# A change to a kernel

A Trainium2 kernel in raw Bass. Each change is traced through the code before it is run; then its result is given, and at the end why.

## The inputs

From the reference program:

~~~python
D_MODEL = 1024
BATCH = 1
SEQ = 256
DEPTH = 2
N_MIXERS = 2
N_RGLRU_LAYERS = (DEPTH + 1) // 2
N_DSA_LAYERS = DEPTH // 2
RMS_EPS = 1e-6
ROPE_THETA = 500000.0
LRU_W = D_MODEL
LRU_BLOCKS = 16
LRU_BW = LRU_W // LRU_BLOCKS
LRU_CONV = 4
LRU_C = 8.0
ATT_HEADS = 8
ATT_HD = 128
ATT_W = ATT_HEADS * ATT_HD
ATT_ROT = ATT_HD // 4
IDX_HEADS = 8
IDX_HD = 64
IDX_ROT = IDX_HD // 4
TOPK_MAX = 256
DSA_Q_BLOCK = 32
MEM_TOKENS = 256
MEM_HEADS = 4
MEM_HD = 128
MEM_W = MEM_HEADS * MEM_HD
D_FF = 2816
FFN_CONV = 3
LRU_IN_SIZES = (LRU_W, LRU_W, MEM_W)
DSA_IN_SIZES = (ATT_W, ATT_W, ATT_W, IDX_HEADS * IDX_HD, IDX_HD, IDX_HEADS, MEM_W)
LRU_IN = sum(LRU_IN_SIZES)
DSA_IN = sum(DSA_IN_SIZES)
kernel_name = "hybrid_rglru_dsa_memxattn_convffn"
~~~

The reference program's inputs, by name, type and shape:

~~~text
x: float32 [1, 256, 1024]
mem: float32 [1, 256, 1024]
positions: int32 [1, 256]
norm_mix: float32 [2, 1024]
norm_ffn: float32 [2, 1024]
mem_norm: float32 [1024]
final_norm: float32 [1024]
w_mem_kv: float32 [2, 1024, 1024]
w_ffn_up: float32 [2, 1024, 5632]
ffn_conv_w: float32 [2, 3, 5632]
ffn_conv_b: float32 [2, 5632]
w_ffn_down: float32 [2, 2816, 1024]
lru_w_in: float32 [1, 1024, 2560]
lru_conv_w: float32 [1, 4, 1024]
lru_conv_b: float32 [1, 1024]
lru_w_a: float32 [1, 16, 64, 64]
lru_b_a: float32 [1, 1024]
lru_w_x: float32 [1, 16, 64, 64]
lru_b_x: float32 [1, 1024]
lru_lambda: float32 [1, 1024]
lru_w_out: float32 [1, 1536, 1024]
dsa_w_in: float32 [1, 1024, 4168]
dsa_w_out: float32 [1, 1536, 1024]
~~~

## The kernel

This version passes the check below. Parts that the changes do not touch are left out, as marked.

~~~python
import math
from contextlib import ExitStack
import numpy as np
import concourse.bass as bass
from concourse import mybir
P = 128
S = 256
D = 1024
NT = S // P
KD = D // P
MEM_H, MEM_HD = 4, 128
MEM_W = MEM_H * MEM_HD
LRU_TAPS = 4
FF = 2816
FFN_TAPS = 3
AH, AD = 8, 128
AROT = AD // 4
IH, ID = 8, 64
IROT = ID // 4
TOPK = min(256, S // 4)
NPAIR = FF // (2 * P)
FC = 2 * FF // P
CAT = (D + MEM_W) // P
EPS = 1e-6
# ... lines 25 to 31 stand in the diff
FILL2_GROUPS = [("tok", "mv")]
L1_GROUPS = [("tok", "iq"), ("tok", "ikw"), ("chan", "mq0"), ("chan", "mq1"),
             ("tok", "v0"), ("tok", "q0"), ("tok", "k0"), ("tok", "q1"), ("tok", "k1"), ("tok", "v1")]
class Group:
    def __init__(self, kind, name, layer, unit, turn, chans, toks):
        self.kind, self.name, self.layer, self.unit, self.pair = kind, name, layer, unit, turn % 2
        self.units = 1 if kind == "chan" else 2
        self.before = chans if kind == "chan" else toks
        self.after = self.before + 2
def place_groups():
    unit, chans, toks, placed, starts = 0, 0, 0, {}, {}
    for key, layer, groups in (("l0", 0, L0_GROUPS), ("out0", 0, 6), ("fill1", 1, FILL1_GROUPS), ("ffn0", 0, 3 * NPAIR),
# ... lines 44 to 58 left out
GROUPS, START, U_END = place_groups()
U_OUT = (START["out0"], START["out1"])
U_FFN = (START["ffn0"], START["ffn1"])
RING = 3
C_MIX, C_FFN, C_MEM, C_LCW, C_LCB, C_BA, C_BX, C_LAM = 0, 16, 32, 40, 72, 80, 88, 96
C_MISC = 104
C_F = (C_FFN_W0, C_FFN_W1) = (C_MISC, C_MISC + (FFN_TAPS + 1) * FC)
NPRM = C_MISC + 2 * (FFN_TAPS + 1) * FC
def trunk(nc, x_in, mem_in, pos_in, norm_mix, norm_ffn, mem_norm, final_norm, w_mem_kv, w_ffn_up, ffn_conv_w,
# ... lines 68 to 72 left out
    with ExitStack() as ctx:
        def sb(name, shape, dt=fp32):
            return ctx.enter_context(nc.sbuf_tensor(name, shape, dt))
        def sem(name):
            return ctx.enter_context(nc.semaphore(name))
        w_raw = sb("w_raw", [P, RING, 2048])
        w_hi = sb("w_hi", [P, RING, 2048], f32r)
        w_lo = sb("w_lo", [P, RING, 2048], f32r)
        x = sb("x_res", [P, NT, D])
        hT = sb("hT", [P, KD, 2, S], f32r)
        memT = sb("memT", [P, KD, 2, S], f32r)
        cat = sb("cat", [P, CAT, 2, S], f32r)
        mkT = sb("mkT", [P, MEM_H, S])
        mv = sb("mv", [P, NT, MEM_W])
        mqT = sb("mqT", [P, MEM_H, S])
        ident = sb("ident", [P, P])
# ... lines 89 to 95 stand in the diff
        sp8 = sb("sp8", [P, 2, KD])
        smax = sb("smax", [P, 2, NT])
        nmax = sb("nmax", [P, 2, NT])
        ssum = sb("ssum", [P, 2, NT])
        rsum = sb("rsum", [P, 2, NT])
        scratch = sb("scratch", [P, 2048])
        arena = sb("arena", [P, 12 * 1024])
        xn = scratch[:, :].rearrange("p (t d) -> p t d", t=NT)
        prob = scratch[:, 0:1024].rearrange("p (b n) -> p b n", b=2)
        probT = scratch[:, 1024:1536]
        chan_low = scratch[:, 1536:2048].rearrange("p (e s) -> p e s", e=2)
        def part(kib, n, pattern=None, **dims):
            v = arena[:, kib * 256:kib * 256 + n]
            return v.rearrange(pattern, **dims) if pattern else v
        B = [part(8 * n, 2048, "p (c s) -> p c s", c=KD) for n in range(6)]
        xbT, xcT, rT, iT, gbT, tT = B
        w_bd = part(40, 2048, "p (w c n) -> p w c n", w=2, c=KD)
        rows = part(16, 640, "p (r c) -> p r c", r=5)
        junk = part(20, 1024)
        mem_tok = part(32, 2048, "p (t d) -> p t d", t=NT)
        inv_t = part(24, NT * 24, "p (t f) -> p t f", t=NT)
        ang = part(25, NT * 24, "p (t f) -> p t f", t=NT)
        turns = part(26, NT * 24, "p (t f) -> p t f", t=NT)
# ... lines 119 to 125 stand in the diff
        ffn_g = part(12, 512, "p (c s) -> p c s", c=2)
        ffn_p = part(14, 512, "p (c s) -> p c s", c=2)
        fill_low = part(20, 512, "p (e s) -> p e s", e=2)
        qk_tok = part(0, 4096, "p (t h d) -> p t h d", t=NT, h=2 * AH)
        v_tok = part(16, 2048, "p (t d) -> p t d", t=NT)
        qkT = part(24, 4096, "p (h s) -> p h s", h=2 * AH)
        ikT = part(28, 512, "p (e s) -> p e s", e=2)
        ikpad = part(30, 512, "p (t e d) -> p t e d", t=NT, e=2)
        iqT = part(32, 1024, "p (c s) -> p c s", c=4)
        iq_tok = part(36, 1024, "p (t h d) -> p t h d", t=NT, h=IH)
        score = part(40, 384)
        kbias = arena[:, 40 * 256 + 384:40 * 256 + 768]
        ikw_tok = part(43, 144, "p (t d) -> p t d", t=NT)
        top8 = arena[:, 43 * 256 + 144:43 * 256 + 160].rearrange("p (t d) -> p t d", t=NT)
        rope_t = part(44, 4 * 128 * NT // 2 * 2, "p (r n) -> p r n", r=4)
        fin_g = part(20, D)
        U = [ctx.enter_context(nc.psum_tensor(f"ps_u{n}", [P, 512], fp32)) for n in range(4)]
        A = [ctx.enter_context(nc.psum_tensor(f"ps_a{n}", [P, 512], fp32)) for n in range(4)]
        SCORES, TURNED, VALUES = U[0:2], U[2], U[3]
        x_in_s = [sem(f"x_loaded{t}") for t in range(NT)]
        mem_in_s, gain_in_s, rows_in_s, taps_in_s, pos_in_s, bd_in_s, fg_in_s = (
# ... lines 147 to 151 left out
        prm_t, prm_ready = sem("prm_transposed"), sem("prm_ready")
        chain = sem("dve_chain")
        lam_exp, lam_ready = sem("lam_exp"), sem("lam_ready")
        trig_args, trig_ready = sem("trig_args"), sem("trig_ready")
        sq_s, std_s, rstd_s, xn_ready = (sem(n) for n in ("squares", "std", "rstd", "xn_ready"))
        n_tr, n_hi, n_lo = sem("norm_transposed"), sem("norm_hi"), sem("norm_lo")
        tile_done, res_done = sem("tile_done"), sem("res_done")
        lowed, summed, copied = sem("chan_lowed"), sem("chan_summed"), sem("tok_copied")
        cv_tap, cv_acc, xc_ready = sem("conv_tap"), sem("conv_acc"), sem("xc_ready")
        gate_mm, gate_sig = sem("gate_mm"), sem("gate_sig")
        l_exp, l_tanh, l_ix, l_a2, l_gain2, l_sqrt, l_bt, l_h, l_gelu, l_y, l_yhi, l_ylo = (
            sem("lru_" + n) for n in ("exp", "tanh", "ix", "a2", "gain2", "sqrt", "bt", "h", "gelu", "y", "yhi", "ylo"))
        at_s, at_sc, at_max, at_nmax, at_exp, at_rs, at_p, at_t, at_pt, at_o, at_hi, at_lo = (
            sem("att_" + n) for n in ("s", "sc", "max", "nmax", "exp", "rsum", "p", "t", "pt", "o", "hi", "lo"))
        ik_zero, rope_i, ik_copied = sem("ik_zero"), sem("rope_i"), sem("ik_copied")
        ix_tr, ix_trc, ix_mm, ix_relu, ix_acc = (sem("idx_" + n) for n in ("tr", "trc", "mm", "relu", "acc"))
        causal_s, top_s, bias_s, bias_ready = sem("causal"), sem("top"), sem("bias"), sem("bias_ready")
# ... lines 169 to 207 left out
        def group(key, name):
            return next(g for g in GROUPS[key] if g.name == name)
        @block.sync
        def _(sp):
            def load(n, slot, k, c, src):
                if not isinstance(n, int) or n >= RING:
                    sp.wait_ge(lo_ready, n - (RING - 1))
                sp.dma_start(w_raw[:, slot, 0:k * c].rearrange("p (k c) -> p k c", k=k), src).then_inc(raw_in[slot], 16)
            x_v = x_in[0].rearrange("(t p) d -> p t d", p=P)
            for t in range(NT):
                sp.dma_start(x[:, t, :], x_v[:, t, :]).then_inc(x_in_s[t], 16)
            for n in range(2):
                load(n, n, *units[n])
            sp.dma_start(mem_tok[:, :, :], mem_in[0].rearrange("(t p) d -> p t d", p=P)).then_inc(mem_in_s, 16)
            load(2, 2, *units[2])
            for l in range(2):
                taps = ffn_conv_w[l].rearrange("k (r c) -> (k r) c", c=P)
                nw = FFN_TAPS * FC
                sp.dma_start(rows[:, 1 + 2 * l, :], taps[0:P]).then_inc(taps_in_s, 16)
# ... lines 227 to 234 stand in the diff
                for e in range(2):
                    sp.dma_start(w_bd[64 * e:64 * e + 64, w, :, 64 * e:64 * e + 64], two[e]).then_inc(bd_in_s, 16)
            def ffn_loads(l):
                first = U_FFN[l]
                def up(n, i, half, slot):
                    load(n, slot, 8, 256, w_ffn_up[l][:, ds(half * FF + i * 256, 256)].rearrange("(k p) c -> p k c", p=P))
                def down(n, i, slot):
                    load(n, slot, 2, 1024, w_ffn_down[l][ds(i * 256, 256), :].rearrange("(k p) c -> p k c", p=P))
                up(first, 0, 0, first % RING)
                up(first + 1, 0, 1, (first + 1) % RING)
                with sp.Fori(1, NPAIR) as i:
                    up(first - 1 + i * 3, i, 0, (first - 1) % RING)
                    up(first + i * 3, i, 1, first % RING)
                    down(first + 1 + i * 3, i - 1, (first + 1) % RING)
                down(first + 3 * NPAIR - 1, NPAIR - 1, (first + 3 * NPAIR - 1) % RING)
# ... lines 250 to 255 left out
            sp.dma_start(fin_g, final_norm.rearrange("(o d) -> o d", o=1).broadcast_to((P, D))).then_inc(fg_in_s, 16)
            out_v = out[0].rearrange("(t p) d -> p t d", p=P)
            for t in range(NT):
                sp.wait_ge(out_ready, t + 1)
                sp.dma_start(out_v[:, t, :], xn[:, t, :]).then_inc(out_s, 16)
            sp.wait_ge(out_s, 16 * NT)
        @block.gpsimd
        def _(pool):
            nc.gpsimd.memset(eps_t[:, :], EPS).then_inc(eps_ready, 1)
# ... lines 265 to 272 left out
            nc.gpsimd.memset(w_bd[:, :, :, :], 0.0).then_inc(bd_zero, 1)
# ... lines 274 to 277 left out
            for h in range(2):
                cs = slice(4 * h, 4 * h + 4)
                pool.wait_ge(gate_sig, 4 * h + 4)
                nc.gpsimd.tensor_tensor(iT[:, cs, :], iT[:, cs, :], xcT[:, cs, :], ALU.mult).then_inc(l_ix, 1)
            pool.wait_ge(unit_done, START["fill2"])
            nc.gpsimd.memset(ikpad[:, :, :, :], 0.0).then_inc(ik_zero, 1)
            def causal(src, n):
                nc.gpsimd.affine_select(out=src[:, 0:P], in_=src[:, 0:P], compare_op=ALU.is_ge, fill=FILL, base=0,
                                        pattern=[[-1, P]], channel_multiplier=1)
                nc.gpsimd.affine_select(out=src[:, P:3 * P], in_=src[:, P:3 * P], compare_op=ALU.is_ge, fill=FILL,
                                        base=P, pattern=[[-1, S]], channel_multiplier=1).then_inc(n, 1)
# ... lines 289 to 293 left out
        def is_mem(m):
            return m < 2 * MEM_H
        def cat_tile(m):
            return KD + m % MEM_H if is_mem(m) else m - 2 * MEM_H
        @block.scalar
        def _(act):
            def copy(dst, src):
                return nc.scalar.activation(dst, src, ACT.Copy)
            def split_hi(n, slot=None, turn=None):
                if isinstance(n, int):
                    if n >= U_END:
                        return
                    slot, turn = n % RING, 16 * (n // RING + 1)
                act.wait_ge(raw_in[slot], turn)
                if not isinstance(n, int) or n >= RING:
# ... lines 309 to 316 stand in the diff
                        act.wait_ge(x_in_s[t], 16)
                    elif k == 1:
                        act.wait_ge(mem_in_s, 16)
                    else:
                        act.wait_ge(res_done, 4 * (k - 2) + 2 * t + 2)
                    nc.scalar.activation(scrap[t], src[:, t, :], ACT.Square, accum_out=ssq[:, t:t + 1]).then_inc(sq_s, 1)
                    act.wait_ge(sq_s, 2 * k + t + 1)
                    nc.scalar.activation(std[:, t:t + 1], ssq[:, t:t + 1], ACT.Sqrt, scale=1.0 / D,
                                         bias=eps_t[:, 0:1]).then_inc(std_s, 1)
            def norm_hi(k, dst, gain, banks):
                for b in range(4):
                    act.wait_ge(n_tr, 4 * k + b + 1)
                    for e in range(2):
                        c = 2 * b + e
                        ins = nc.scalar.activation(dst[:, c, 0, :], banks[b][:, e * S:(e + 1) * S], ACT.Copy,
                                                   scale=prm[:, gain + c:gain + c + 1])
                    ins.then_inc(n_hi, 1)
            def chan_lows(g, banks=None, buf=chan_low):
                act.wait_ge(unit_done, g.unit + 1)
                for e in range(2):
                    if g.before:
                        act.wait_ge(summed, g.before + e - 1)
                    src = (banks or A[2 * g.pair:2 * g.pair + 2])[e]
                    copy(buf[:, e, :], src[:, S:2 * S]).then_inc(lowed, 1)
            def tok_copies(g, dsts, banks=None):
                act.wait_ge(unit_done, g.unit + 2)
                for t in range(NT):
                    src = (banks or A[2 * g.pair:2 * g.pair + 2])[t]
                    copy(dsts[t], src[:, 0:dsts[t].free_size()]).then_inc(copied, 1)
# ... lines 346 to 355 left out
            def turned_of(m):
# ... lines 357 to 359 left out
                width = 2 * S if is_mem(m) else 3 * P
                copy(probT[:, 0:width], TURNED[:, 0:width]).then_inc(at_pt, 1)
            def values_hi(m):
                act.wait_ge(at_o, m + 1)
                copy(cat[:, cat_tile(m), 0, :], VALUES[:, 0:S]).then_inc(at_hi, 1)
            def heads(step, lo, hi_):
                if lo <= step - 2 < hi_:
                    values_hi(step - 2)
                if lo <= step - 1 < hi_:
                    turned_of(step - 1)
# ... lines 370 to 375 stand in the diff
            split_hi(0)
            act.wait_ge(prm_t, 1)
            copy(prm[:, 0:16], U[0][:, 0:16]).then_inc(prm_ready, 1)
            act.wait_ge(prm_ready, 1)
            norm_hi(0, hT, C_MIX, A)
            split_hi(1)
            split_hi(2)
# ... lines 383 to 417 stand in the diff
                for c in range(4 * h, 4 * h + 4):
                    nc.scalar.activation(xbT[:, c, :], rT[:, c, :], ACT.Exp, scale=sp8[:, 1, c:c + 1]).then_inc(l_exp, 1)
                    nc.scalar.activation(tT[:, c, :], rT[:, c, :], ACT.Tanh, scale=sp8[:, 0, c:c + 1]).then_inc(l_tanh, 1)
                cs = slice(4 * h, 4 * h + 4)
# ... lines 422 to 458 stand in the diff
            norm_stats(2, x, [xn[:, 0, :], xn[:, 1, :]])
            split_hi(U_OUT[0] + 5 + 3)
            for i, g in enumerate(GROUPS["fill1"]):
                chan_lows(g, U[2 * i:2 * i + 2], fill_low)
                if i == 0:
                    norm_hi(2, hT, C_FFN, A)
                split_hi(g.unit + 3)
            def ffn(l):
                first = U_FFN[l]
                cw, cb = C_F[l], C_F[l] + FFN_TAPS * FC
                def turn(ahead, i):
                    return ((first + ahead) // RING + 1) * 16 + i * 16
                def half(i, h, unit, ahead):
                    act.wait_ge(unit_done, unit + 1)
                    for c in range(2):
                        copy(ffn_low[:, 2 * h + c, :], U[2 * h + c][:, S:2 * S]).then_inc(f_low[l], 1)
                    if ahead is not None:
                        split_hi(first + ahead + i * 3, (first + ahead) % RING, turn(ahead, i))
                    for c in range(2):
                        ch = i * 2 + (h * (FC // 2) + c)
                        act.wait_ge(f_sum[l], i * 4 + (2 * h + c + 1))
                        nc.scalar.activation(ffn_y[:, 2 * h + c, :], ffn_u[:, 2 * h + c, :], ACT.Identity,
                                             bias=prm[:, ds(cb + ch, 1)], scale=prm[:, ds(cw + 2 * FC + ch, 1)]).then_inc(f_tap[l], 1)
                def tail(i, ahead, used):
# ... lines 483 to 486 left out
                    if used:
                        act.wait_ge(unit_done, first + 2 + i * 3)
                    act.wait_ge(f_prod[l], i + 1)
                    copy(cat[:, 0:2, 0, :], ffn_p[:, :, :]).then_inc(f_hi[l], 1)
# ... lines 491 to 531 left out
            def qk_turned(c, half):
                for b in range(2 * half, 2 * half + 2):
                    act.wait_ge(q_tr, 4 * c + b + 1)
                    h = 4 * c + 2 * (b % 2) + AH * (b // 2)
                    copy(qkT[:, h:h + 2, :].rearrange("p h s -> p (h s)"), U[b % 2][:, :]).then_inc(q_trc, 1)
            def dense(name, mid, end):
                g = g1[name]
                if g.kind == "chan":
                    chan_lows(g)
                    split_hi(g.unit + 3)
                else:
                    mid()
                    split_hi(g.unit + 3)
                    tok_copies(g, place(name))
                    end()
                    split_hi(g.unit + 4)
# ... lines 548 to 553 left out
            for b in range(3):
                act.wait_ge(ix_tr, b + 1)
                dst = ikT[:, :, :] if b == 2 else iqT[:, 2 * b:2 * b + 2, :]
                copy(dst.rearrange("p c s -> p (c s)"), U[b][:, :]).then_inc(ix_trc, 1)
# ... lines 558 to 582 left out
        def _(dve):
            TT, TS, STT = nc.vector.tensor_tensor, nc.vector.tensor_scalar, nc.vector.scalar_tensor_tensor
# ... lines 585 to 589 left out
            def split_lo(n, slot=None):
                if isinstance(n, int):
                    if n >= U_END:
                        return
                    slot = n % RING
                size = unit_size(n)
                dve.wait_ge(hi_ready, n + 1)
                TT(w_lo[:, slot, 0:size], w_raw[:, slot, 0:size], w_hi[:, slot, 0:size].bitcast(fp32),
                   ALU.subtract).then_inc(lo_ready, 1)
            def norm_scale(k, t, dst, src):
                dve.wait_ge(std_s, 2 * k + t + 1)
                nc.vector.reciprocal(rstd[:, t:t + 1], std[:, t:t + 1]).then_inc(rstd_s, 1)
                dve.wait_ge(rstd_s, 2 * k + t + 1)
                if k < 5:
                    TS(dst[:, t, :], src[:, t, :], rstd[:, t:t + 1], None, ALU.mult).then_inc(xn_ready, 1)
            def norm_lo(k, dst, gain, banks):
                for b in range(4):
                    dve.wait_ge(n_hi, 4 * k + b + 1)
                    for e in range(2):
                        c = 2 * b + e
                        ins = STT(dst[:, c, 1, :], banks[b][:, e * S:(e + 1) * S], prm[:, gain + c:gain + c + 1],
                                  dst[:, c, 0, :].bitcast(fp32), ALU.mult, ALU.subtract)
                    ins.then_inc(n_lo, 1)
            def chan_sums(g, dsts, banks=None, buf=chan_low):
                for e in range(2):
                    dve.wait_ge(lowed, g.before + e + 1)
                    src = (banks or A[2 * g.pair:2 * g.pair + 2])[e]
                    TT(dsts[e], src[:, 0:S], buf[:, e, :], ALU.add).then_inc(summed, 1)
            def scores_max(m):
# ... lines 619 to 622 left out
                else:
                    if m >= 2:
                        dve.wait_ge(at_t, m - 1)
                    STT(prob[:, b, 0:3 * P], SCORES[b][:, 0:3 * P], AD ** -0.5, kbias, ALU.mult, ALU.add).then_inc(at_sc, 1)
                    dve.wait_ge(at_sc, m - 2 * MEM_H + 1)
# ... lines 628 to 632 left out
                TS(nmax[:, b, :], smax[:, b, :], -scale, None, ALU.mult).then_inc(at_nmax, 1)
# ... lines 634 to 641 left out
            def values_lo(m):
                dve.wait_ge(at_hi, m + 1)
                c = cat_tile(m)
                TT(cat[:, c, 1, :], VALUES[:, 0:S], cat[:, c, 0, :].bitcast(fp32), ALU.subtract).then_inc(at_lo, 1)
            def heads(step, lo, hi_):
                if lo <= step < hi_:
                    scores_max(step)
                if lo <= step - 2 < hi_:
                    values_lo(step - 2)
                if lo <= step < hi_:
                    prob_scale(step)
            def residual(k, last_unit, t):
# ... lines 654 to 656 left out
                    dve.wait_ge(unit_done, last_unit + 1)
                for n in range(2):
                    xs = x[:, t, 512 * n:512 * n + 512]
                    TT(xs, xs, A[2 * t + n][:, :], ALU.add).then_inc(res_done, 1)
            def residual_norm(k, last_unit):
                residual(k - 2, last_unit, 0)
# ... lines 663 to 677 stand in the diff
                        w = C_LCW + 8 * (LRU_TAPS - 1 - tap) + c
                        if tap == 1:
                            dve.wait_ge(cv_tap, c + 1)
                        else:
# ... lines 682 to 691 stand in the diff
                link(TT(s1, u, den, ALU.mult))
                link(TT(s2, s1, s1, ALU.mult))
                link(TS(q, s2, 1.0 / 17, None, ALU.mult))
                for odd in range(15, 1, -2):
                    link(STT(q, q, 1.0 / odd, s2, ALU.add, ALU.mult))
                link(STT(q, q, 1.0, s1, ALU.add, ALU.mult))
                link(TS(den, lam, -1.0, 0.0, ALU.mult, ALU.max))
                link(STT(q, q, 2.0, den, ALU.mult, ALU.add))
                TS(sp8[:, 0, :], q, 8.0, None, ALU.mult)
                TS(sp8[:, 1, :], q, -8.0, None, ALU.mult).then_inc(lam_ready, 1)
            def angles():
                dve.wait_ge(pos_in_s, 16 * NT)
                dve.wait_ge(inv_ready, 1)
                link(nc.vector.tensor_copy(pos_f, pos_i))
                for t in range(NT):
                    link(TS(ang[:, t, :], inv_t[:, t, :], pos_f[:, t:t + 1], None, ALU.mult))
                magic = 1.5 * 2.0 ** 23
                link(TS(turns, ang, 1.0 / (2 * math.pi), magic, ALU.mult, ALU.add))
                link(TS(turns, turns, -magic, None, ALU.add))
                c1 = 6.28125
                c2 = round((2 * math.pi - c1) * 2 ** 18) / 2 ** 18
                c3 = 2 * math.pi - c1 - c2
                for c in (c1, c2, c3):
                    link(STT(ang, turns, -c, ang, ALU.mult, ALU.add))
                top = float(np.nextafter(np.float32(math.pi), np.float32(0)))
                link(TS(wrap, ang, math.pi / 2, None, ALU.add))
                link(TS(turns, wrap, math.pi, -2 * math.pi, ALU.is_gt, ALU.mult))
# ... lines 719 to 744 stand in the diff
                dve.wait_ge(l_a2, h + 1)
                STT(tT[:, cs, :], xcT[:, cs, :], 1.0, tT[:, cs, :], ALU.add, ALU.mult).then_inc(l_gain2, 1)
            def recurrence(h):
                cs = slice(4 * h, 4 * h + 4)
                dve.wait_ge(l_sqrt, h + 1)
                dve.wait_ge(l_ix, h + 1)
                TT(iT[:, cs, :], iT[:, cs, :], rT[:, cs, :], ALU.mult).then_inc(l_bt, 1)
                dve.wait_ge(l_bt, h + 1)
                for c in range(4 * h, 4 * h + 4):
# ... lines 754 to 773 stand in the diff
                dve.wait_ge(l_h, 4 * h + 4)
                TT(xbT[:, cs, :], tT[:, cs, :], gbT[:, cs, :], ALU.mult).then_inc(l_y, 1)
            for h in range(2):
# ... lines 777 to 782 stand in the diff
            split_lo(U_OUT[0] + 5 + 3)
            for i, g in enumerate(GROUPS["fill1"]):
                chan_sums(g, [mkT[:, 2 * i + e, :] for e in range(2)], U[2 * i:2 * i + 2], fill_low)
                if i == 0:
                    norm_lo(2, hT, C_FFN, A)
                split_lo(g.unit + 3)
            def ffn(l):
                first = U_FFN[l]
                cw = C_F[l]
                def half(i, h, ahead):
                    for c in range(2):
                        dve.wait_ge(f_low[l], i * 4 + (2 * h + c + 1))
                        TT(ffn_u[:, 2 * h + c, :], U[2 * h + c][:, 0:S], ffn_low[:, 2 * h + c, :],
# ... lines 796 to 810 left out
                def tail(i, ahead):
                    dve.wait_ge(f_silu[l], i + 1)
                    dve.wait_ge(f_conv[l], i * 4 + 4)
                    TT(ffn_p[:, :, :], ffn_g[:, :, :], ffn_y[:, 2:4, :], ALU.mult).then_inc(f_prod[l], 1)
# ... lines 815 to 851 left out
            def rope_chunk(name, count):
                h = 4 * int(name[1]) + (AH if name[0] == "k" else 0)
                dve.wait_ge(copied, g1[name].after)
                rope(qk_tok[:, :, h:h + 4, :], AROT // 2, 0, rope_q, count)
            def idx_sums(steps):
                for step in steps:
                    hp, t = step // NT, step % NT
                    width = (t + 1) * P
                    dst = score[:, 0:P] if t == 0 else score[:, P:3 * P]
                    dve.wait_ge(ix_relu, step + 1)
                    for e in range(2):
# ... lines 863 to 865 left out
                        if h == 0:
                            TS(dst, src, w, None, ALU.mult).then_inc(ix_acc, 1)
                        else:
                            dve.wait_ge(ix_acc, 2 * step + e if e else 2 * step - 2)
                            STT(dst, src, w, dst, ALU.mult, ALU.add).then_inc(ix_acc, 1)
# ... lines 871 to 883 left out
            dve.wait_ge(trig_ready, 1)
            dve.wait_ge(copied, g1["ikw"].after)
# ... lines 886 to 890 left out
            TS(ikw_tok[:, :, ID:], ikw_tok[:, :, ID:], IH ** -0.5, None, ALU.mult).then_inc(ik_copied, 1)
# ... lines 892 to 923 left out
            TS(kbias, score, PICKED, FILL, ALU.not_equal, ALU.mult).then_inc(bias_s, 1)
# ... lines 925 to 949 left out
            for t in range(NT):
                norm_scale(5, t, None, None)
                STT(xn[:, t, :], x[:, t, :], rstd[:, t:t + 1], fin_g, ALU.mult, ALU.mult).then_inc(out_ready, 1)
        @block.tensor
        def _(pe):
            mm = nc.tensor.matmul
# ... lines 956 to 1010 left out
            def wait_evacuated(g):
                pe.wait_ge(summed if g.kind == "chan" else copied, g.after)
            def dense(key, name, lhs, mid=None, end=None, norm=None):
                groups = GROUPS[key]
                at = [g.name for g in groups].index(name)
                if at >= 2:
                    wait_evacuated(groups[at - 2])
                for j in range(groups[at].units):
                    dense_unit(groups[at], j, lhs, None, norm)
                    for do in (mid, end)[j + 2 - groups[at].units:][:1]:
                        if do is not None:
                            do()
            def out_unit(l, j, tiles=range(NT)):
                n, k0, last = U_OUT[l] + j, out_order[j], j == 5
                if j == 0 and 0 in tiles:
                    for g in GROUPS["l0" if l == 0 else "l1"][-2:]:
# ... lines 1027 to 1032 stand in the diff
                ins = tok_major(n % RING, D, 2, cat, k0, j == 0, last, [A[0:2], A[2:4]],
                                tile_done if last else None, None, tiles)
                if NT - 1 in tiles:
                    ins.then_inc(unit_done, 1)
            def scores(m):
                b = m % 2
                if m >= 2:
                    if is_mem(m - 2):
                        pe.wait_ge(at_exp, m - 1)
                    else:
                        pe.wait_ge(at_sc, m - 1 - 2 * MEM_H)
                if is_mem(m):
                    h = m % MEM_H
                    for t in range(NT):
                        ins = mm(SCORES[b][:, t * S:(t + 1) * S], mqT[:, h, t * P:(t + 1) * P], mkT[:, h, :],
# ... lines 1048 to 1067 left out
            def values(m):
                pe.wait_ge(at_pt, m + 1)
                if m:
                    pe.wait_ge(at_lo, m)
# ... lines 1072 to 1081 left out
            def heads(step, lo, hi_):
                if lo <= step < hi_:
                    scores(step)
                if lo <= step - 2 < hi_:
                    values(step - 2)
                if lo <= step - 1 < hi_:
                    turn(step - 1)
            pe.wait_ge(consts, 1)
            norm_transpose(0, xn, A)
            pe.wait_ge(gain_in_s, 16)
            transpose(U[0][:, 0:16], rows[0:16, 0, :]).then_inc(prm_t, 1)
            dense("l0", "x0", hT, norm=0)
            pe.wait_ge(rows_in_s, 16 * 7)
            pe.wait_ge(taps_in_s, 16 * 6)
            nw2 = (FFN_TAPS + 1) * FC - P
            transpose(U[1][:, 0:C_MISC], rows[0:C_MISC, 0, :])
            for l in range(2):
                transpose(U[1][:, C_F[l]:C_F[l] + P], rows[:, 1 + 2 * l, :])
# ... lines 1100 to 1130 stand in the diff
                dense_unit(g, 0, memT, U[2 * i:2 * i + 2])
                if i == 0:
                    norm_transpose(2, xn, A)
            def ffn(l, norm, fillers=()):
                first = U_FFN[l]
                def up(i, h, n, slot, norm_=None):
                    weights(n)
                    if fillers and isinstance(i, int) and i == 0:
                        pe.wait_ge(summed, fillers[h].after)
                    if not (isinstance(i, int) and i == 0):
                        pe.wait_ge(f_sum[l], i * 4 - 4 + (2 * h + 2))
                    chan_major(slot, 0, hT, U[2 * h], norm_)
                    chan_major(slot, 1, hT, U[2 * h + 1]).then_inc(unit_done, 1)
# ... lines 1144 to 1170 left out
            pe.wait_ge(copied, g.after)
# ... lines 1172 to 1202 left out
            def heads1(step):
                if step == 4:
                    pe.wait_ge(ix_relu, IH)
                    pe.wait_ge(summed, group("l1", "mq1").after)
                if step == 8:
                    pe.wait_ge(q_trc, 4)
                if step == 10:
                    pe.wait_ge(copied, group("l1", "v1").after)
# ... lines 1211 to 1260 left out
~~~

## The check

Each version is built for the chip and then run in the instruction-level simulator with its race detector on. The run must end, and the outputs must be finite and agree with the reference within bounds. A version can fail by a data race, a semaphore race, a deadlock, NaN or inf, wrong values, a read of memory that it has not written, or a refusal by the build. The simulator fills memory that was never written with NaN and refuses most reads of bytes that still belong to an earlier tile. The race detector takes semaphore waits and drains, with what follows from them, as order. Queue order serves between TensorE's matmuls and transposes, except in the row-tile case below; on another engine it does not order a compute instruction's write after an earlier compute instruction's read, whatever the distance. It also counts as data races, when nothing orders them, two engines on one PSUM bank and 32-partition quadrant, reads included; two matmuls from different row tiles of one tiling mode into one bank and quadrant; and two Pool instructions in which different Q7 cores both read or both write the same 16 partitions, the cores being counted from each operand's start partition. A wait on an engine's compute instruction covers its earlier compute instructions. Most reads of SBUF or PSUM bytes last written under another tensor's name are refused, padding included.

## Change 1, to the kernel above

~~~diff
--- before.py
+++ after.py
@@ -25,7 +25,7 @@
 THETA = 500000.0
 FILL = -3.0e38
 PICKED = -3.4e38
-L0_GROUPS = [("chan", "x0"), ("chan", "x1"), ("chan", "x2"), ("chan", "x3"), ("chan", "mq0"), ("chan", "mq1"),
+L0_GROUPS = [("chan", "x0"), ("chan", "x1"), ("chan", "mq0"), ("chan", "x2"), ("chan", "x3"), ("chan", "mq1"),
              ("chan", "mk0"), ("chan", "mk1"), ("tok", "mv"),
              ("chan", "gate0"), ("chan", "gate1"), ("chan", "gate2"), ("chan", "gate3")]
 FILL1_GROUPS = [("chan", "mk0"), ("chan", "mk1")]
@@ -89,7 +89,7 @@
         prm = sb("prm", [P, NPRM])
         trig = sb("trig", [P, 2, NT, 24])
         eps_t = sb("eps_t", [P, 1])
-        warm = sb("warm", [P, 1])
+        warm = sb("warm", [P, 16])
         ssq = sb("ssq", [P, NT])
         std = sb("std", [P, NT])
         rstd = sb("rstd", [P, NT])
@@ -119,7 +119,7 @@
         wrap = part(27, NT * 24, "p (t f) -> p t f", t=NT)
         pos_i = part(28, NT).bitcast(i32)
         pos_f = part(29, NT)
-        lam_t = part(30, 6 * KD, "p (r c) -> p r c", r=6)
+        lam_t = scratch[:, 0:6 * KD].rearrange("p (r c) -> p r c", r=6)
         ffn_low = part(0, 1024, "p (c s) -> p c s", c=4)
         ffn_u = part(4, 1024, "p (c s) -> p c s", c=4)
         ffn_y = part(8, 1024, "p (c s) -> p c s", c=4)
@@ -227,8 +227,6 @@
                 sp.dma_start(rows[0:nw - P, 2 + 2 * l, :], taps[P:nw]).then_inc(taps_in_s, 16)
                 sp.dma_start(rows[nw - P:nw - P + FC, 2 + 2 * l, :],
                              ffn_conv_b[l].rearrange("(r c) -> r c", c=P)).then_inc(taps_in_s, 16)
-            for t in range(NT):
-                sp.dma_start(pos_i[:, t:t + 1], pos_in[0, t * P:(t + 1) * P].rearrange("(p o) -> p o", o=1)).then_inc(pos_in_s, 16)
             sp.wait_ge(bd_zero, 1)
             for w, src in enumerate((lru_w_a, lru_w_x)):
                 two = src[0].rearrange("(c e) i d -> e i c d", e=2)
@@ -309,8 +307,10 @@
                     act.wait_ge(unit_done, n - (RING - 1))
                 size = unit_size(n)
                 copy(w_hi[:, slot, 0:size], w_raw[:, slot, 0:size]).then_inc(hi_ready, 1)
+            loads = [0]
             def load_table(func):
-                nc.scalar.activation(warm[:, :], eps_t[:, :], func)
+                nc.scalar.activation(warm[:, loads[0]:loads[0] + 1], eps_t[:, :], func)
+                loads[0] += 1
             def norm_stats(k, src, scrap):
                 for t in range(NT):
                     if k == 0:
@@ -370,6 +370,8 @@
                 if lo <= step < hi_:
                     exp_of(step)
             act.dma_start(rows[0:16, 0, :], norm_mix.rearrange("a (r c) -> (a r) c", c=P)).then_inc(gain_in_s, 16)
+            for t in range(NT):
+                act.dma_start(pos_i[:, t:t + 1], pos_in[0, t * P:(t + 1) * P].rearrange("(p o) -> p o", o=1)).then_inc(pos_in_s, 16)
             act.wait_ge(eps_ready, 1)
             load_table(ACT.Sqrt)
             norm_stats(0, x, [xn[:, 0, :], xn[:, 1, :]])
@@ -383,35 +385,42 @@
             norm_stats(1, mem_tok, [junk, junk])
             def conv_taps(j):
                 for c in (2 * j, 2 * j + 1):
-                    act.wait_ge(summed, c + 1)
+                    act.wait_ge(summed, g0[f"x{j}"].before + c - 2 * j + 1)
                     nc.scalar.activation(xcT[:, c, :], xbT[:, c, :], ACT.Identity, bias=prm[:, C_LCB + c:C_LCB + c + 1],
                                          scale=prm[:, C_LCW + 24 + c:C_LCW + 25 + c]).then_inc(cv_tap, 1)
             g0 = {g.name: g for g in GROUPS["l0"]}
-            for j in range(4):
-                g = g0[f"x{j}"]
-                chan_lows(g)
-                split_hi(g.unit + 3)
-                if j == 0:
-                    act.wait_ge(prm_t, 2)
-                    copy(prm[:, 16:], U[1][:, 16:NPRM]).then_inc(prm_ready, 1)
-                    act.wait_ge(prm_ready, 2)
+            def lows_hi(name):
+                chan_lows(g0[name])
+                split_hi(g0[name].unit + 3)
+            lows_hi("x0")
+            act.wait_ge(prm_t, 2)
+            copy(prm[:, 16:], U[1][:, 16:NPRM]).then_inc(prm_ready, 1)
+            act.wait_ge(prm_ready, 2)
+            conv_taps(0)
+            lows_hi("x1")
+            conv_taps(1)
+            lows_hi("mq0")
+            norm_hi(1, memT, C_MEM, U)
+            for j in (2, 3):
+                lows_hi(f"x{j}")
                 conv_taps(j)
-                if j == 1:
-                    norm_hi(1, memT, C_MEM, U)
             act.wait_ge(lam_exp, 1)
             nc.scalar.activation(lam_t[:, 1, :], lam_t[:, 0, :], ACT.Exp, scale=-1.0).then_inc(lam_exp, 1)
             act.wait_ge(trig_args, 1)
             nc.scalar.activation(trig[:, 0], ang[:, :, :], ACT.Sin)
             nc.scalar.activation(trig[:, 1], wrap[:, :, :], ACT.Sin).then_inc(trig_ready, 1)
             load_table(ACT.Sigmoid)
-            for name in ("mq0", "mq1"):
-                chan_lows(g0[name])
-                split_hi(g0[name].unit + 3)
-            for c in range(KD):
-                act.wait_ge(gate_mm, c + 1)
-                nc.scalar.activation(rT[:, c, :], U[c % 4][:, 0:S], ACT.Sigmoid, bias=prm[:, C_BA + c:C_BA + c + 1])
-                nc.scalar.activation(iT[:, c, :], U[c % 4][:, S:2 * S], ACT.Sigmoid,
-                                     bias=prm[:, C_BX + c:C_BX + c + 1]).then_inc(gate_sig, 1)
+            lows_hi("mq1")
+            def sigmoids(cs):
+                for c in cs:
+                    act.wait_ge(gate_mm, c + 1)
+                    nc.scalar.activation(rT[:, c, :], U[c % 4][:, 0:S], ACT.Sigmoid, bias=prm[:, C_BA + c:C_BA + c + 1])
+                    nc.scalar.activation(iT[:, c, :], U[c % 4][:, S:2 * S], ACT.Sigmoid,
+                                         bias=prm[:, C_BX + c:C_BX + c + 1]).then_inc(gate_sig, 1)
+            act.wait_ge(trig_ready, 1)
+            sigmoids(range(4))
+            lows_hi("mk0")
+            sigmoids(range(4, KD))
             def decay(h):
                 act.wait_ge(gate_sig, KD)
                 act.wait_ge(lam_ready, 1)
@@ -422,37 +431,37 @@
                 act.wait_ge(l_exp, 4 * h + 4)
                 act.wait_ge(l_ix, h + 1)
                 nc.scalar.activation(xcT[:, cs, :], xbT[:, cs, :], ACT.Square).then_inc(l_a2, 1)
-            chan_lows(g0["mk0"])
-            split_hi(g0["mk0"].unit + 3)
             decay(0)
-            chan_lows(g0["mk1"])
-            split_hi(g0["mk1"].unit + 3)
+            lows_hi("mk1")
             decay(1)
+            heads(0, 0, MEM_H)
+            split_hi(g0["mv"].unit + 3)
+            tok_copies(g0["mv"], [mv[:, t, :] for t in range(NT)])
+            heads(1, 0, MEM_H)
             load_table(ACT.Sqrt)
-            split_hi(g0["mv"].unit + 3)
             for h in range(2):
                 cs = slice(4 * h, 4 * h + 4)
                 act.wait_ge(l_gain2, h + 1)
                 nc.scalar.activation(rT[:, cs, :], tT[:, cs, :], ACT.Sqrt).then_inc(l_sqrt, 1)
             load_table(ACT.Exp)
-            tok_copies(g0["mv"], [mv[:, t, :] for t in range(NT)])
             split_hi(g0["mv"].unit + 4)
             for j in range(4):
                 g = g0[f"gate{j}"]
                 chan_lows(g)
-                split_hi(g.unit + 3)
-                heads(j, 0, MEM_H)
-            heads(4, 0, MEM_H)
-            heads(5, 0, MEM_H)
+                heads(j + 2, 0, MEM_H)
+                if j < 3:
+                    split_hi(g.unit + 3)
+            load_table(ACT.Gelu_apprx_tanh)
             act.wait_ge(summed, g0["gate3"].after)
             for h in range(2):
                 cs = slice(4 * h, 4 * h + 4)
                 nc.scalar.activation(gbT[:, cs, :], gbT[:, cs, :], ACT.Gelu_apprx_tanh).then_inc(l_gelu, 1)
-            split_hi(U_OUT[0] + 3)
             for h in range(2):
                 cs = slice(4 * h, 4 * h + 4)
                 act.wait_ge(l_y, h + 1)
                 copy(cat[:, cs, 0, :], xbT[:, cs, :]).then_inc(l_yhi, 1)
+            split_hi(g0["gate3"].unit + 3)
+            split_hi(U_OUT[0] + 3)
             for j in range(1, 5):
                 split_hi(U_OUT[0] + j + 3)
             load_table(ACT.Sqrt)
@@ -663,15 +672,6 @@
                 residual(k - 2, last_unit, 1)
                 for t in range(NT):
                     norm_scale(k, t, xn, x)
-            for t in range(NT):
-                norm_scale(0, t, xn, x)
-            split_lo(0)
-            dve.wait_ge(prm_ready, 1)
-            norm_lo(0, hT, C_MIX, A)
-            split_lo(1)
-            split_lo(2)
-            for t in range(NT):
-                norm_scale(1, t, mem_tok, mem_tok)
             def conv_sums(j):
                 for tap in range(1, LRU_TAPS):
                     for c in (2 * j, 2 * j + 1):
@@ -682,10 +682,12 @@
                             dve.wait_ge(cv_acc, 4 * j + 2 * (tap - 2) + c % 2 + 1)
                         STT(xcT[:, c, tap:], xbT[:, c, 0:S - tap], prm[:, w:w + 1], xcT[:, c, tap:], ALU.mult,
                             ALU.add).then_inc(xc_ready if tap == LRU_TAPS - 1 else cv_acc, 1)
-            def softplus():
+            def softplus(first):
                 lam = prm[:, C_LAM:C_LAM + KD]
                 absl, u, den, s1, s2, q = (lam_t[:, r, :] for r in range(6))
-                STT(absl, lam, -1.0, lam, ALU.mult, ALU.max).then_inc(lam_exp, 1)
+                if first:
+                    STT(absl, lam, -1.0, lam, ALU.mult, ALU.max).then_inc(lam_exp, 1)
+                    return
                 dve.wait_ge(lam_exp, 2)
                 link(TS(den, u, 2.0, None, ALU.add))
                 link(nc.vector.reciprocal(den, den))
@@ -719,26 +721,37 @@
                 link(TT(wrap, wrap, turns, ALU.add))
                 link(TS(wrap, wrap, top, -top, ALU.min, ALU.max))
                 TS(ang, ang, top, -top, ALU.min, ALU.max).then_inc(trig_args, 1)
+            for t in range(NT):
+                norm_scale(0, t, xn, x)
+            angles()
+            split_lo(0)
+            dve.wait_ge(prm_ready, 1)
+            norm_lo(0, hT, C_MIX, A)
+            split_lo(1)
+            split_lo(2)
+            for t in range(NT):
+                norm_scale(1, t, mem_tok, mem_tok)
             g0 = {g.name: g for g in GROUPS["l0"]}
-            for j in range(4):
-                g = g0[f"x{j}"]
-                chan_sums(g, [xbT[:, 2 * j + e, :] for e in range(2)])
-                split_lo(g.unit + 3)
-                dve.wait_ge(prm_ready, 2)
+            def sums_lo(name, dst):
+                n = int(name[-1])
+                chan_sums(g0[name], [dst[:, 2 * n + e, :] for e in range(2)])
+                split_lo(g0[name].unit + 3)
+            sums_lo("x0", xbT)
+            dve.wait_ge(prm_ready, 2)
+            conv_sums(0)
+            sums_lo("x1", xbT)
+            conv_sums(1)
+            sums_lo("mq0", mqT)
+            norm_lo(1, memT, C_MEM, U)
+            for j in (2, 3):
+                sums_lo(f"x{j}", xbT)
+                if j == 3:
+                    softplus(True)
                 conv_sums(j)
-                if j == 0:
-                    angles()
-                if j == 1:
-                    norm_lo(1, memT, C_MEM, U)
-            softplus()
-            for j in range(2):
-                g = g0[f"mq{j}"]
-                chan_sums(g, [mqT[:, 2 * j + e, :] for e in range(2)])
-                split_lo(g.unit + 3)
-            for j in range(2):
-                g = g0[f"mk{j}"]
-                chan_sums(g, [mkT[:, 2 * j + e, :] for e in range(2)])
-                split_lo(g.unit + 3)
+            sums_lo("mq1", mqT)
+            softplus(False)
+            sums_lo("mk0", mkT)
+            sums_lo("mk1", mkT)
             def gain2(h):
                 cs = slice(4 * h, 4 * h + 4)
                 dve.wait_ge(l_tanh, 4 * h + 4)
@@ -754,20 +767,20 @@
                     nc.vector.tensor_tensor_scan(tT[:, c, :], xbT[:, c, :], iT[:, c, :], 0.0, ALU.mult,
                                                  ALU.add).then_inc(l_h, 1)
             gain2(0)
+            heads(0, 0, MEM_H)
+            gain2(1)
             split_lo(g0["mv"].unit + 3)
-            gain2(1)
+            heads(1, 0, MEM_H)
             recurrence(0)
             split_lo(g0["mv"].unit + 4)
             for j in range(4):
                 g = g0[f"gate{j}"]
                 chan_sums(g, [gbT[:, 2 * j + e, :] for e in range(2)])
-                split_lo(g.unit + 3)
-                heads(j, 0, MEM_H)
+                heads(j + 2, 0, MEM_H)
                 if j == 0:
                     recurrence(1)
-            heads(4, 0, MEM_H)
-            heads(5, 0, MEM_H)
-            split_lo(U_OUT[0] + 3)
+                if j < 3:
+                    split_lo(g.unit + 3)
             for h in range(2):
                 cs = slice(4 * h, 4 * h + 4)
                 dve.wait_ge(l_gelu, h + 1)
@@ -777,6 +790,8 @@
                 cs = slice(4 * h, 4 * h + 4)
                 dve.wait_ge(l_yhi, h + 1)
                 TT(cat[:, cs, 1, :], xbT[:, cs, :], cat[:, cs, 0, :].bitcast(fp32), ALU.subtract).then_inc(l_ylo, 1)
+            split_lo(g0["gate3"].unit + 3)
+            split_lo(U_OUT[0] + 3)
             for j in range(1, 5):
                 split_lo(U_OUT[0] + j + 3)
             residual_norm(2, U_OUT[0] + 5)
@@ -1027,6 +1042,8 @@
                         wait_evacuated(g)
                 if l == 0 and k0 in (0, 4):
                     pe.wait_ge(l_ylo, k0 // 4 + 1)
+                if l == 0 and k0 >= KD:
+                    pe.wait_ge(at_lo, k0 - KD + 2)
                 if l == 1 and k0 < KD:
                     pe.wait_ge(at_lo, 2 * MEM_H + k0 + 2)
                 weights(n)
@@ -1100,31 +1117,34 @@
                 last = transpose(U[1][:, C_F[l] + P:C_F[l] + P + nw2], rows[0:nw2, 2 + 2 * l, :])
             last.then_inc(prm_t, 1)
             dense("l0", "x1", hT)
+            dense("l0", "mq0", hT)
             pe.wait_ge(prm_ready, 2)
             norm_transpose(1, mem_tok, U)
-            for name in ("x2", "x3", "mq0", "mq1"):
+            for name in ("x2", "x3", "mq1"):
                 dense("l0", name, hT)
+            def gates(cs):
+                for c in cs:
+                    pe.wait_ge(xc_ready, c + 1)
+                    if c >= 4:
+                        pe.wait_ge(gate_sig, c - 3)
+                    mm(U[c % 4][:, 0:S], w_bd[:, 0, c, :], xcT[:, c, :], start=True, stop=True)
+                    mm(U[c % 4][:, S:2 * S], w_bd[:, 1, c, :], xcT[:, c, :], start=True, stop=True).then_inc(gate_mm, 1)
             pe.wait_ge(bd_in_s, 64)
             pe.wait_ge(n_lo, 8)
-            for c in range(KD):
-                pe.wait_ge(xc_ready, c + 1)
-                if c >= 4:
-                    pe.wait_ge(gate_sig, c - 3)
-                mm(U[c % 4][:, 0:S], w_bd[:, 0, c, :], xcT[:, c, :], start=True, stop=True)
-                mm(U[c % 4][:, S:2 * S], w_bd[:, 1, c, :], xcT[:, c, :], start=True, stop=True).then_inc(gate_mm, 1)
-            for name in ("mk0", "mk1", "mv"):
-                dense("l0", name, memT)
+            gates(range(4))
+            dense("l0", "mk0", memT)
+            gates(range(4, KD))
+            dense("l0", "mk1", memT)
+            def heads0(step):
+                if step == 0:
+                    pe.wait_ge(gate_sig, KD)
+                    pe.wait_ge(summed, group("l0", "mk1").after)
+                if step == 2:
+                    pe.wait_ge(copied, group("l0", "mv").after)
+                heads(step, 0, MEM_H)
+            dense("l0", "mv", memT, lambda: heads0(0), lambda: heads0(1))
             for j in range(4):
-                def step(j=j):
-                    if j == 0:
-                        pe.wait_ge(gate_sig, KD)
-                        pe.wait_ge(copied, group("l0", "mv").after)
-                        pe.wait_ge(summed, group("l0", "mk1").after)
-                    heads(j, 0, MEM_H)
-                dense("l0", f"gate{j}", hT, end=step)
-            heads(4, 0, MEM_H)
-            heads(5, 0, MEM_H)
-            pe.wait_ge(at_lo, MEM_H)
+                dense("l0", f"gate{j}", hT, end=lambda: heads0(j + 2))
             for j in range(6):
                 out_unit(0, j)
             for i, g in enumerate(GROUPS["fill1"]):
~~~

### Trace

1. Hunks in order.
- `L0_GROUPS`: mq0 moves third. New `before`: x0 0, x1 2, mq0 4, x2 6, x3 8, mq1 10, mk0 12, mk1 14, gate0 16. Units, assuming l0 starts at 0: x0 0 up to mk1 7, mv 8-9, gates 10-13, out0 14-19.
- `warm` grows to 16 columns.
- `lam_t` moves to `scratch[:, 0:48]`, which aliases `xn` and `prob[:, 0]`.
- The `pos_i` loads move from SP to ACT (`pos_in_s`).
- `load_table` writes a new column per call.
- ACT layer 0 is reordered: `conv_taps` wait, `trig_ready` wait, split sigmoids, earlier `heads`, later `split_hi`.
- DVE: `angles()` earlier, `softplus` split in two, sums and `heads` reordered.
- PE: `at_lo` wait moves into `out_unit`, gates split, `heads0`.

2. `warm`: the printed calls are Sqrt, Sigmoid, Sqrt, Exp, Gelu, Sqrt, six columns. Further calls are left out. The tile grows by 60 bytes per partition.

3. `pos_i` at arena KiB 28 is a plain copy on an HWDGE queue. `angles()` keeps `pos_in_s >= 16 * NT` = 32 and `inv_ready`. Both DMAs are ACT's second and third instructions, so nothing blocks them. The place of `inv_ready` on Pool is left out.

4. `conv_taps(j)`: j=0 waits `summed` 1, 2; j=1 3, 4; j=2 7, 8; j=3 9, 10. DVE sums run x0, x1, mq0, x2, x3, which gives the same numbers. The `cv_tap`, `cv_acc` and `xc_ready` counts keep their j order.

5. Can softplus deadlock? DVE issues `softplus(True)` after `sums_lo("x3")`, whose `split_lo(7)` needs `split_hi(7)` in ACT's `lows_hi("x3")`. That comes before `act.wait_ge(lam_exp, 1)`. The Exp then raises `lam_exp` to 2 for `softplus(False)`. There is no cycle.

6. `lam_t` against earlier users of `xn`. PE reads `xn` in `norm_transpose(0, xn, A)`. `norm_lo(0)` waits `n_hi` 4, which follows `n_tr` 4, and precedes `softplus(True)` on DVE. The later writer is `prob[:, 0]` in ACT's `exp_of(0)`, after `decay` waited `lam_ready`, which the last softplus instruction raises. Both sides are ordered.

7. Does `rT` overwrite `rows`, `junk`, or does `iT` overwrite `ang` and `wrap` (KiB 24-27) too early? `act.wait_ge(trig_ready, 1)` orders the Sin reads before the sigmoids and carries `trig_args` with it. PE's transposes of `rows` precede `gate_mm`. `junk` writes are waited by `sq_s`.

8. Gate banks. `norm_transpose(1, mem_tok, U)` follows `prm_ready` 2. `gates(range(4))` follows `n_lo >= 8`. ACT needs `gate_mm` 1-4 after `lows_hi("mq1")`, then unit 6, then `gate_mm` 5-8. PE issues gates 0-3, mk0, gates 4-7 with `gate_sig >= c - 3`, the same order. mk0 needs x3 evacuated, `summed` 10, which is early.

9. Weights ring. ACT splits 3, 4, 5, 6, 7, 8 (mq1), 9 (mk0), 10 (mk1), 11, 12, 13, 14, 15, then 16, 17. DVE keeps that order. Each `split_hi(n)` waits `unit_done >= n - 2`. `split_hi(11)` needs unit 8, issued before `heads0(0)`.

10. PE order: unit 8, `heads0(0)`, unit 9, `heads0(1)`, unit 10, `heads0(2)`, and so on to unit 13, `heads0(5)`. The lambda runs inside its own `dense` call, so `j` is current. `heads0(0)` waits `summed` 16, which covers mq0, mq1, mk0, mk1, and `gate_sig` 8, which frees U.

11. Deadlock through step 0 and 1? DVE: `sums_lo("mk1")` needs `lowed` and `split_hi(10)`, both in `lows_hi("mk1")`. `gain2(0)` needs `decay(0)`. `scores_max(0)` needs PE scores(0), `exp_of(0)` follows, `prob_scale(0)` follows that. `gain2(1)` needs `decay(1)`, issued before ACT's `heads(0)`. ACT then waits units 8 and 9, and unit 9 needs only `split_lo(9)`. `turned_of(0)` needs `turn(0)`, which needs `prob_scale(0)`. DVE `split_lo(11)` precedes `heads(1)`, and `split_hi(11)` precedes ACT's `heads(1)`. `recurrence(0)` waits the Sqrt that follows `exp_of(1)`. All of these resolve.

12. Steps 2 to 5. Before j=0, ACT `split_hi(12)` needs unit 9. Unit 10 needs weights 10 and mk1 evacuated. `values(0)` needs `at_pt` 1 and `copied` 2. Unit 11 needs `split_lo(11)`, done. Unit 12 needs `split_lo(12)`, before the DVE loop, and gate0 sums. Unit 13 needs `split_lo(13)`, after DVE `heads(2)` and `recurrence(1)`, both free of unit 13. j=3: `values(3)` waits `at_pt` 4 from ACT step 4 and `at_lo` 3 from DVE step 4.

13. A banks. Pair alternates by turn: mk1 1, mv 0, gate0 1, gate1 0. mv waits mk0 evacuated, gate1 waits mv `copied`. `dense` derives these from the list order.

14. `gbT` (KiB 32-40) over `mem_tok`, and `tT` over `w_bd`: the gate sums follow the `norm_transpose(1)` chain, and Tanh follows `gate_sig` 8.

15. Delayed `split_hi(16)`, `split_hi(17)`. They follow the `l_y` waits. DVE's `l_y` needs `l_gelu`, which needs `summed` 24, and `l_h` 8. None needs units 14 or later. `split_hi(16)` needs unit 13; `split_hi(17)` needs unit 14, whose weights were split at j=1, and whose `l_ylo` or `at_lo` is raised before DVE's `split_lo(16)`. `raw_in` for 16 needs `lo_ready` 14, reached at `split_lo(13)`.

16. The removed `pe.wait_ge(at_lo, MEM_H)`. Units with k0 = 8 and 10 now wait `at_lo` 2 and 4, covering cat tiles 8-9 and 10-11. What else did it order? Fill1 matmuls write U[0:2] and U[2:4] after all six out units, one of which has k0 = 10 and waits `at_lo` 4; TensorE queue order carries it. `out_order` is left out. Out units write only A, after `wait_evacuated` of gate2 and gate3.

17. Layer 0 `mkT` rewritten by fill1 sums, and `xn` rewritten by `norm_stats(2)`: both follow out-unit completion, hence the last PE heads and `at_lo` 4.

18. `chan_low` writes wait `summed >= before + e - 1`, in list order on both engines. `tok_copies(mv)` and `exp_of` touch A and U, separate banks. Stages `scores_max` and `exp_of` share a SCORES bank by waits that are left out and unchanged.

19. `decay(h)` overwrites `xbT` after `gate_sig` 8, which follows `xc_ready` 8, the last conv reads. `rT` Sqrt waits `l_gain2`, which follows `l_tanh`.

20. No certain fault appears in the printed lines. The riskiest new accesses are `lam_t` in `scratch`, closed by `act.wait_ge(lam_ready, 1)` before `exp_of(0)`, and U reuse by fill1, closed by `pe.wait_ge(at_lo, k0 - KD + 2)`. The remaining risk is a race in lines left out. The version should pass.

Verdict before the run: it passes the check (chance of passing: 77 in 100).

### Result

The version passed the check.

## Why change 1 passed

A near version failed with a data race:

~~~text
RaceCondition: Single-core race (core 0)
WRITE(arena) without proper synchronization with prior op READ(arena) which is Activation instruction #50, but this WRITE is only synchronized with Activation instructions through #47.
Prior Instruction I-413 : ACT Activation wait:S[chan_summed]>=5 out=[dt.float32@arena_set+3072:[[12288, 128], [1, 256]]] in=[dt.float32@arena_set+1024:[[12288, 128], [1, 256]], dt.float32@prm_set+76:[[456, 128], [1, 1]], dt.float32@prm_set+68:[[456, 128], [1, 1]], 0] func=ActivationFunctionType.Identity  update:S[conv_tap]++1
[cut]
~~~

From that version to this one:

~~~diff
--- before.py
+++ after.py
@@ -90,5 +90,5 @@
         trig = sb("trig", [P, 2, NT, 24])
         eps_t = sb("eps_t", [P, 1])
-        warm = sb("warm", [P, 1])
+        warm = sb("warm", [P, 16])
         ssq = sb("ssq", [P, NT])
         std = sb("std", [P, NT])
@@ -308,6 +308,8 @@
                 size = unit_size(n)
                 copy(w_hi[:, slot, 0:size], w_raw[:, slot, 0:size]).then_inc(hi_ready, 1)
+            loads = [0]
             def load_table(func):
-                nc.scalar.activation(warm[:, :], eps_t[:, :], func)
+                nc.scalar.activation(warm[:, loads[0]:loads[0] + 1], eps_t[:, :], func)
+                loads[0] += 1
             def norm_stats(k, src, scrap):
                 for t in range(NT):
@@ -384,5 +386,5 @@
             def conv_taps(j):
                 for c in (2 * j, 2 * j + 1):
-                    act.wait_ge(summed, c + 1)
+                    act.wait_ge(summed, g0[f"x{j}"].before + c - 2 * j + 1)
                     nc.scalar.activation(xcT[:, c, :], xbT[:, c, :], ACT.Identity, bias=prm[:, C_LCB + c:C_LCB + c + 1],
                                          scale=prm[:, C_LCW + 24 + c:C_LCW + 25 + c]).then_inc(cv_tap, 1)
@@ -416,4 +418,5 @@
                     nc.scalar.activation(iT[:, c, :], U[c % 4][:, S:2 * S], ACT.Sigmoid,
                                          bias=prm[:, C_BX + c:C_BX + c + 1]).then_inc(gate_sig, 1)
+            act.wait_ge(trig_ready, 1)
             sigmoids(range(4))
             lows_hi("mk0")
~~~

The riskiest place is the ScalarE wait in `conv_taps`. With `mq0` third in `L0_GROUPS`, its two sums take `summed` 5 and 6, so `x2` sums raise 7 and 8, and `x3` sums 9 and 10. The line `act.wait_ge(summed, g0[f"x{j}"].before + c - 2 * j + 1)` gives 7 for c = 4, exactly the sum that writes `xbT[:, 4, :]`.

The near version kept `act.wait_ge(summed, c + 1)`, which was right while `x0` to `x3` came first and the count equalled c + 1. Its I-413 shows `chan_summed>=5`, input at arena offset 1024 (`xbT[:, 4, :]`), output at 3072 (`xcT[:, 4, :]`) and bias `prm` 76 = `C_LCB + 4`: the tap for c = 4. A count of 5 is met by the first `mq0` sum, so the read is not ordered with the write of that chunk. The message is cut; the numbers fit the first `TT` of `chan_sums` for `x2` as the writer: its wait on `lowed` covers the first `chan_lows` copy (#47), and the second copy and the `split_hi` copy stand between that and the tap (#50).

The rule comes from the check and the message: two engines are ordered only by semaphore waits or drains that reach the producer, directly or through a chain. The Trainium skill, "Trainium Architecture — The Big Picture", also says engines synchronize only through semaphores. Behaviour on a chip: not run.

The trace in hindsight. The forecast was right. Step 4 decided it: waits 1, 2; 3, 4; 7, 8; 9, 10 match the order of the sums x0, x1, mq0, x2, x3. Step 20 named other accesses as riskiest and left this wait out.



Steps 3 (`inv_ready`), 2 (further `load_table` calls), 16 (`out_order`) and 18 (waits of `scores_max`, `exp_of`) rested on left-out lines; step 1 assumed unit 0. The pass settles these for the simulator only.

To carry over. When a group is moved within a list whose members increment one counting semaphore, recompute every wait on that semaphore that was written from a loop index, and check that each count reaches the increment of the producer of the bytes read, or that of a later compute instruction of its engine.
